# A change to a kernel

A Trainium2 kernel in Tile for eight cores. Each change is traced through the code before it is run; then its result is given, and at the end why.

## The inputs

From the reference program:

~~~python
D_MODEL = 1024
BATCH = 1
SEQ = 1024
DEPTH = 1
MIX_WIDTH = D_MODEL
POOL_WIDTH = MIX_WIDTH // 2
POOL_WINDOWS = (2, 4, 8, 16)
N_POOL_GROUPS = len(POOL_WINDOWS)
POOL_GROUP_DIM = POOL_WIDTH // N_POOL_GROUPS
ATTN_WIDTH = MIX_WIDTH - POOL_WIDTH
HEAD_DIM = 64
N_Q_HEADS = ATTN_WIDTH // HEAD_DIM
N_KV_HEADS = 2
GQA_GROUP = N_Q_HEADS // N_KV_HEADS
WINDOW = 128
BLOCK = 128
N_BUCKETS = 32
MAX_EXACT = N_BUCKETS // 2
MAX_DISTANCE = 128
IN_WIDTH = POOL_WIDTH + N_Q_HEADS * HEAD_DIM + 2 * N_KV_HEADS * HEAD_DIM
D_FF = -(-(8 * D_MODEL) // (3 * 256)) * 256
EPS = 1e-6
NEG_INF = -1e30
kernel_name = "hybrid_pool_swa_sink_t5bias_block"
_drawn_inputs = setup_float32
def setup_float32(seed: int = 0) -> dict:
    key = jax.random.key(0)
    ks = jax.random.split(key, 16)
    f32 = jnp.float32
    def w(k, shape, fan_in):
        return jax.random.normal(k, shape, f32) * (fan_in ** -0.5)
    def gain(k, shape):
        return 1.0 + 0.05 * jax.random.normal(k, shape, f32)
    return {
        "x": jax.random.normal(ks[0], (BATCH, SEQ, D_MODEL), f32),
        "g_pre_mix": gain(ks[1], (DEPTH, D_MODEL)),
        "w_in": w(ks[2], (DEPTH, D_MODEL, IN_WIDTH), D_MODEL),
        "w_pool": w(ks[3], (DEPTH, N_POOL_GROUPS, POOL_GROUP_DIM, POOL_GROUP_DIM), POOL_GROUP_DIM),
        "pool_scale": 1.0 + 0.1 * jax.random.normal(ks[4], (DEPTH, POOL_WIDTH), f32),
        "rel_bias": 0.5 * jax.random.normal(ks[5], (N_BUCKETS, N_Q_HEADS), f32),
        "sinks": 0.5 * jax.random.normal(ks[6], (DEPTH, N_Q_HEADS), f32),
        "w_out": w(ks[7], (DEPTH, MIX_WIDTH, D_MODEL), MIX_WIDTH),
        "g_post_mix": gain(ks[8], (DEPTH, D_MODEL)),
        "g_pre_ffn": gain(ks[9], (DEPTH, D_MODEL)),
        "w_gate": w(ks[10], (DEPTH, D_MODEL, D_FF), D_MODEL),
        "w_up": w(ks[11], (DEPTH, D_MODEL, D_FF), D_MODEL),
        "w_down": w(ks[12], (DEPTH, D_FF, D_MODEL), D_FF),
        "g_post_ffn": gain(ks[13], (DEPTH, D_MODEL)),
    }
def setup_float32(seed=0):
    import zlib
    import numpy as np
    out = dict(_drawn_inputs(seed))
    spreads = {}
    factors = {'sinks': 8.0}
    for name, (base, spread) in spreads.items():
        noise = np.random.default_rng([zlib.crc32(name.encode()), seed]).standard_normal(out[name].shape)
        drawn = base * np.exp(spread * noise) if base else spread * noise
        out[name] = __import__('jax').numpy.asarray(drawn.astype(out[name].dtype))
    for name, factor in factors.items():
        out[name] = (out[name] * factor).astype(out[name].dtype)
    return out
def setup_inputs():
    return {k: jnp.asarray(v).astype(jnp.bfloat16) for k, v in setup_float32(0).items()}
~~~

## The kernel

This version passes the check below.

~~~python
import math
import ml_dtypes
import numpy as np
import concourse.bass as bass
import concourse.tile as tile
from concourse import mybir
from concourse.libnrt import (
    PhysicalAddress,
    get_dma_mask_from_physical,
    logical_to_physical_core_id,
)
BF = mybir.dt.bfloat16
F32 = mybir.dt.float32
ALU = mybir.AluOpType
ACTF = mybir.ActivationFunctionType
ET = mybir.EngineType
NEG = -1e30
EPS = 1e-6
NF = 11
def input_shard_spec():
    return {
        "x": (None, ("core_a", "core_b", "hbm"), None),
        "w_gate": (None, None, "hbm"),
        "w_up": (None, None, "hbm"),
        "w_down": (None, None, "hbm"),
    }
def _bucket_onehot():
    onehot = np.zeros((32, 128), np.float32)
    for n in range(128):
        if n < 16:
            b = n
        else:
            b = min(16 + int(math.log(n / 16.0) / math.log(8.0) * 16.0), 31)
        onehot[b, 127 - n] = 1.0
    return onehot.astype(ml_dtypes.bfloat16)
def _core_table():
    p = np.arange(128)[:, None]
    n = np.arange(128)[None, :]
    t = np.full((8, 128, 2, 128), 0.0, np.float32)
    t[:, :, 0, :] = np.where(n > 127 - p, 0.0, NEG)
    t[:, :, 1, :] = np.where(n <= 127 - p, 0.0, NEG)
    t[0, :, 0, :] = NEG
    return t.astype(ml_dtypes.bfloat16)
def _band_tables():
    cur = np.zeros((8, 128, 4, 128), np.float32)
    prev = np.zeros((8, 32, 4, 128), np.float32)
    n = np.arange(128)
    for r in range(8):
        for s in range(4):
            w = (2, 4, 8, 16)[s]
            cnt = np.minimum(n + 1, w) if r == 0 else np.full(128, w)
            lag = n[None, :] - n[:, None]
            cur[r, :, s, :] = ((lag >= 0) & (lag < w)) / cnt[None, :] - (lag == 0)
            if r:
                prev[r, :, s, :] = ((lag[96:] + 128) < w) / cnt[None, :]
    return cur.astype(ml_dtypes.bfloat16), prev.astype(ml_dtypes.bfloat16)
def kernel(tc, ins, outs):
    nc = tc.nc
    out = outs[0]
    c_onehot = nc.inline_tensor(_bucket_onehot(), name="c_onehot")
    c_core = nc.inline_tensor(_core_table(), name="c_core")
    cur, prev = _band_tables()
    c_band = nc.inline_tensor(cur, name="c_band")
    c_bandp = nc.inline_tensor(prev, name="c_bandp")
    c_id = nc.inline_tensor(
        np.stack([np.eye(128), np.eye(128)[::-1]], 1).astype(ml_dtypes.bfloat16),
        name="c_id",
    )
    d_rb = nc.dram_tensor("d_rb", [256, 8], BF)
    with (
        tc.sbuf_pool(name="sb", bufs=1) as sb,
        tc.sbuf_pool(name="wk", bufs=2) as wk,
        tc.psum_pool(name="pp", bufs=8) as pp,
        tc.manual_schedule(),
    ):
        _kernel(tc, nc, ins, out, sb, wk, pp, c_onehot, c_core, c_band, c_bandp, c_id, d_rb)
def _send(tc, cc, plan, sem, acquire=None, senders=lambda r: range(8) if r == 0 else ()):
    for arm in tc.SwitchCoreId([ET.Pool], n=512):
        rank = arm.logical % 8
        base = arm.logical - rank
        for tgt, o, i in plan(rank):
            phys = logical_to_physical_core_id(base + tgt, arm.node_id_4)
            pa = PhysicalAddress.from_phys(phys)
            mask = get_dma_mask_from_physical(arm.pa.phys, phys)
            cc.remote_dma(o, i, remote_sem=sem, pid=pa.pnc, routing_id=pa.rid,
                          dma_engine_mask=mask)
        if acquire is not None:
            total = 0
            for r in senders(rank):
                ps = logical_to_physical_core_id(base + r, arm.node_id_4)
                total += bin(get_dma_mask_from_physical(ps, arm.pa.phys)).count("1")
            if total:
                cc.wait_inc(sem, total, acquire=[acquire])
def _kernel(tc, nc, ins, out, sb, wk, pp, c_onehot, c_core, c_band, c_bandp, c_id, d_rb):
    x2d = ins["x"][0]
    win = ins["w_in"][0].rearrange("(c p) n -> p c n", p=128)
    def bank(nm):
        return pp.tile([128, 512], F32, name=nm, tag="ps")
    def after(ins_, on):
        tc.add_manual_dep(
            ins_.ins, on.ins.name,
            mybir.DependencyInfo(mybir.DependencyClass.Sync, mybir.DependencyReason.DATA),
            reason="paced load")
    h2T = sb.tile([128, 2, 8, 128], BF, name="h2T")
    x2o = sb.tile([128, 2, 512], BF, name="x2o")
    rxa = sb.tile([128, 2, NF, 128], BF, name="rxa")
    rxk = sb.tile([128, 3, 128], BF, name="rxk")
    rxu = sb.tile([128, 512], BF, name="rxu")
    rxs = sb.tile([128, 2, 1], F32, name="rxs")
    gat = sb.tile([128, 2, 4, 1024], BF, name="gat")
    ids = sb.tile([128, 2, 128], BF, name="ids")
    xt = sb.tile([128, 1024], BF, name="xt")
    wkv = sb.tile([128, 8, 256], BF, name="wkv")
    wq = sb.tile([128, 8, 512], BF, name="wq")
    wu = sb.tile([128, 8, 512], BF, name="wu")
    wout = sb.tile([128, 8, 1024], BF, name="wout")
    relb = sb.tile([32, 8], BF, name="relb")
    oneh = sb.tile([32, 128], BF, name="oneh")
    gr = sb.tile([8, 128], BF, name="gr")
    gr2 = sb.tile([12, 128], BF, name="gr2")
    snk = sb.tile([128, 8], BF, name="snk")
    cm = sb.tile([128, 2, 128], BF, name="cm")
    wpl = sb.tile([128, 4, 128], BF, name="wpl")
    gpm = sb.tile([128, 1024], BF, name="gpm")
    gpf = sb.tile([128, 512], BF, name="gpf")
    wg = sb.tile([128, 8, 1408], BF, name="wg")
    wup = sb.tile([128, 8, 1408], BF, name="wup")
    wdn = sb.tile([128, 2 * NF, 512], BF, name="wdn")
    wgv = ins["w_gate"][0].rearrange("(c p) n -> p c n", p=128)
    wuv = ins["w_up"][0].rearrange("(c p) n -> p c n", p=128)
    nc.sync.dma_start(out=xt[:], in_=x2d[:, :])
    nc.scalar.dma_start(out=oneh[:], in_=c_onehot[:])
    nc.gpsimd.dma_start(out=relb[:], in_=ins["rel_bias"][:, :])
    nc.sync.dma_start(out=ids[:], in_=c_id[:])
    nc.sync.dma_start(out=wkv[:], in_=win[:, :, 1024:1280])
    nc.sync.dma_start(out=wq[:, 0:4, 0:256], in_=win[:, 0:4, 512:768])
    t_pid = nc.tensor.partition_id()
    t_tp = t_pid % 2
    aoff = [nc.tensor.snap(t_tp * (NF * 128)), nc.tensor.snap(t_tp * (-NF * 128) + NF * 128)]
    nc.gpsimd.dma_start(out=gr[:], in_=ins["g_pre_mix"][0].rearrange("(c p) -> c p", p=128))
    p_pid = nc.gpsimd.partition_id()
    bandc = sb.tile([128, 4, 128], BF, name="bandc")
    bandp = sb.tile([128, 4, 128], BF, name="bandp")
    mhalf = sb.tile([128, 1], F32, name="mhalf")
    nc.vector.memset(mhalf[:], -0.5)
    ident, anti = ids[:, 0, :], ids[:, 1, :]
    warm = sb.tile([128, 1], F32, name="warm")
    nc.scalar.activation(warm[:], mhalf[:], ACTF.Exp)
    rps = bank("rps")
    wz = sb.tile([128, 512], BF, name="wz")
    nc.vector.memset(wz[:], 0.0)
    def warm_pe(n):
        wps = bank("wps")
        for _ in range(n):
            nc.tensor.matmul(wps[:], lhsT=wz[:, 0:128], rhs=wz[:], start=True, stop=True)
    warm_pe(3)
    nc.tensor.matmul(rps[:, 0:8], lhsT=oneh[:], rhs=relb[:], start=True, stop=True)
    rb = sb.tile([128, 8], BF, name="rb")
    xms = sb.tile([128, 2, 1], F32, name="xms")
    xjk = sb.tile([128, 1024], BF, name="xjk")
    nc.scalar.activation(xjk[:, 0:512], xt[:, 0:512], ACTF.Square, scale=1.0 / 32.0, accum_out=xms[:, 0, :])
    nc.vector.scalar_tensor_tensor(xjk[:, 512:1024], xt[:, 512:1024], 1.0 / 1024.0, xt[:, 512:1024],
                                   ALU.mult, ALU.mult, accum_out=xms[:, 1, :])
    nc.vector.tensor_copy(rb[:], rps[:, 0:8])
    last = []
    circ = sb.tile([128, 128, 8], BF, name="circ")
    bias1 = sb.tile([128, 4, 2, 128], BF, name="bias1")
    def load(o, i):
        d = nc.sync.dma_start(out=o, in_=i)
        if len(last) >= 3:
            after(d, last[-3])
        last.append(d)
        return d
    nc.sync.dma_start(out=d_rb[:].rearrange("(j p) h -> p j h", j=2),
                      in_=rb[:].unsqueeze(1).to_broadcast([128, 2, 8]))
    load(wq[:, 4:8, 0:256], win[:, 4:8, 512:768])
    load(wq[:, :, 256:512], win[:, :, 768:1024])
    nc.sync.dma_start(out=circ[:], in_=bass.AP(d_rb[:].tensor, 0, [[8, 128], [1, 1024]]))
    wo = ins["w_out"][0]
    def loads1(dep):
        after(load(wu[:, :, 0:256], win[:, :, 0:256]), dep)
        load(wu[:, :, 256:512], win[:, :, 256:512])
        wo_load(2)
        wo_load(3)
        load(wout[:, 0, :], wo[0:128, :])
    def wo_load(j):
        return load(wout[:, 2 * j:2 * j + 2, :], wo[256 * j:256 * j + 256, :].rearrange("(c p) n -> p c n", p=128))
    def loads1b(dep):
        after(load(wout[:, 1, :], wo[128:256, :]), dep)
        wo_load(1)
        return loads2()
    def loads2():
        load(gpm[:], ins["g_post_mix"][:, :].to_broadcast([128, 1024]))
        ffn_cols = [(a, a + 256 if a < 1280 else 1408) for a in range(0, 1408, 256)]
        ffn_pieces = []
        for a, b in ffn_cols:
            ffn_pieces += [(wg[:, :, a:b], wgv[:, :, a:b]), (wup[:, :, a:b], wuv[:, :, a:b])]
        for p in ffn_pieces:
            load(*p)
        pid = nc.sync.partition_id()
        s_tp = pid % 2
        for half in range(2):
            for a in range(0, NF, 4):
                b = min(a + 4, NF)
                r = (s_tp * 1408 if half == 0 else s_tp * -1408 + 1408) + a * 128
                load(wdn[:, half * NF + a:half * NF + b, :],
                     ins["w_down"][0][bass.ds(r, (b - a) * 128), :].rearrange("(c p) n -> p c n", p=128))
        load(gpf[:], ins["g_post_ffn"][:, bass.ds(s_tp * 512, 512)].to_broadcast([128, 512]))
        return pid
    gkf = sb.tile([128, 20], F32, name="gkf")
    nsnk = sb.tile([128, 8], F32, name="nsnk")
    def rstd_of(early, late, nm):
        e = wk.tile([128, 1], F32, name=f"e_{nm}", tag="e_rstd", bufs=4)
        r = wk.tile([128, 1], F32, name=f"r_{nm}", tag="r_rstd", bufs=4)
        nc.gpsimd.tensor_scalar_add(e[:], early, EPS)
        nc.gpsimd.tensor_tensor(e[:], late, e[:], ALU.add)
        nc.gpsimd.tensor_tensor(r[:], e[:], mhalf[:], ALU.pow)
        return r
    def sumsq(ap, n, nm, eng="act"):
        junk = wk.tile([128, n], BF, name=f"j_{nm}", tag=f"junk_{eng}{n}")
        ms = wk.tile([128, 1], F32, name=f"ms_{nm}", tag="ms", bufs=8)
        if eng == "act":
            nc.scalar.activation(junk[:], ap, ACTF.Square, scale=1.0 / 32.0, accum_out=ms[:])
        else:
            nc.vector.scalar_tensor_tensor(junk[:], ap, 1.0 / 1024.0, ap, ALU.mult, ALU.mult,
                                           accum_out=ms[:])
        return ms
    def mkdiag(r, nm):
        diag = wk.tile([128, 128], BF, name=f"dg_{nm}", tag="diag")
        nc.vector.tensor_scalar_mul(diag[:], ident, r[:])
        return diag
    TPB = ((0, 1), (2, 3, 7), (4, 5, 6))
    def tp_pe(src, diag, nm):
        res = [bank(f"tp_{nm}{i}") for i in range(3)]
        for b, cs in enumerate(TPB):
            for j, c in enumerate(cs):
                nc.tensor.matmul(res[b][:, j * 128:(j + 1) * 128],
                                 lhsT=src[:, c * 128:(c + 1) * 128], rhs=diag[:],
                                 start=True, stop=True)
        return res
    def tp_ev(res, gsel, dst):
        for b in (0, 2):
            lo, n = TPB[b][0], len(TPB[b])
            nc.vector.tensor_tensor(
                dst[:, lo:lo + n, :], res[b][:, 0:n * 128].rearrange("p (c n) -> p c n", c=n),
                gkf[:, 8 * gsel + lo:8 * gsel + lo + n].unsqueeze(2).to_broadcast([128, n, 128]), ALU.mult)
        for j, c in enumerate(TPB[1]):
            nc.scalar.activation(dst[:, c, :], res[1][:, j * 128:(j + 1) * 128],
                                 ACTF.Copy, scale=gkf[:, 8 * gsel + c:8 * gsel + c + 1])
    hT = sb.tile([128, 8, 128], BF, name="hT")
    kvo = sb.tile([128, 3, 128], BF, name="kvo")
    qT = sb.tile([128, 4, 128], BF, name="qT")
    uN = sb.tile([128, 512], BF, name="uN")
    mixT = sb.tile([128, 8, 128], BF, name="mixT")
    def proj_q(v):
        qps = bank(f"qps{v}")
        for j in range(2):
            c = 2 * v + j
            for k in range(8):
                nc.tensor.matmul(qps[:, j * 128:(j + 1) * 128],
                                 lhsT=wq[:, k, c * 128:(c + 1) * 128],
                                 rhs=hT[:, k, :], start=(k == 0), stop=(k == 7))
        nc.scalar.activation(qT[:, 2 * v:2 * v + 2, :],
                             qps[:, 0:256].rearrange("p (a n) -> p a n", a=2), ACTF.Copy, scale=0.125)
    def proj_kv():
        kps, vps = bank("kps"), bank("vps")
        for k in range(8):
            nc.tensor.matmul(kps[:, 0:128], lhsT=wkv[:, k, 0:128], rhs=hT[:, k, :],
                             start=(k == 0), stop=(k == 7))
        for k in range(8):
            nc.tensor.matmul(vps[:, 0:128], lhsT=hT[:, k, :], rhs=wkv[:, k, 128:256],
                             start=(k == 0), stop=(k == 7))
        nc.scalar.copy(kvo[:, 0, :], kps[:, 0:128])
        nc.scalar.copy(kvo[64:128, 1, :], kps[0:64, 0:128])
        e = nc.scalar.copy(kvo[0:64, 1, :], kps[64:128, 0:128])
        nc.vector.tensor_copy(kvo[:, 2, :], vps[:, 0:128])
        _send(tc, cc, lambda r: [((r + 1) % 8, rxk[:], kvo[:])], cc.sems[8])
        return e
    def halo_wait(sem, dst):
        _send(tc, cc, lambda r: [], sem, acquire=dst, senders=lambda r: ((r - 1) % 8,))
    def proj_u(ups, j):
        for k in range(8):
            nc.tensor.matmul(ups[:, j * 256:(j + 1) * 256], lhsT=hT[:, k, :],
                             rhs=wu[:, k, j * 256:(j + 1) * 256], start=(k == 0), stop=(k == 7))
    def u_ev(ups, eng):
        e = eng(uN[:], ups[:])
        _send(tc, cc, lambda r: [((r + 1) % 8, rxu[96:128, :], uN[96:128, :])], cc.sems[12])
        return e
    def band_mm():
        bp = bank("bp")
        for s in range(4):
            nc.tensor.matmul(bp[:, s * 128:(s + 1) * 128], lhsT=uN[:, s * 128:(s + 1) * 128],
                             rhs=bandc[:, s, :], start=(s == 0), stop=False)
        for s in range(4):
            nc.tensor.matmul(bp[:, s * 128:(s + 1) * 128], lhsT=rxu[96:128, s * 128:(s + 1) * 128],
                             rhs=bandp[96:128, s, :], start=False, stop=(s == 3))
        dT = wk.tile([128, 4, 128], BF, name="dT", tag="dT")
        nc.vector.tensor_copy(dT[:], bp[:].rearrange("p (s n) -> p s n", s=4))
        return dT
    def sc_args(i):
        kv, par = i // 2, i % 2
        return kv, par, slice(par * 64, (par + 1) * 64), kv ^ par
    def scores_own(i):
        kv, par, ps, ab = sc_args(i)
        res = bank(f"sps{i}")
        h0 = 4 * kv + par
        rv = res[:].rearrange("p (a k n) -> p a k n", a=2, k=2)
        if kv:
            nc.tensor.matmul(res[:].rearrange("p (a n) -> p a n", a=2), lhsT=anti,
                             rhs=bias1[:, par:par + 3:2, :, :].rearrange("p a k n -> p a (k n)"),
                             start=True, stop=False)
        else:
            nc.tensor.matmul(rv, lhsT=anti, rhs=cm[:].unsqueeze(1).to_broadcast([128, 2, 2, 128]),
                             start=True, stop=False)
            for kb in range(2):
                nc.tensor.matmul(rv[:, :, kb, :], lhsT=anti,
                                 rhs=circ[:, :, h0:h0 + 3:2].rearrange("p n h -> p h n"),
                                 start=False, stop=False)
        for hp in range(2):
            nc.tensor.matmul(res[:, hp * 256 + 128:(hp + 1) * 256], lhsT=qT[ps, 2 * kv + hp, :],
                             rhs=kvo[ps, ab, :], start=False, stop=False)
        return res
    def scores_halo(i, res):
        kv, par, ps, ab = sc_args(i)
        for hp in range(2):
            nc.tensor.matmul(res[:, hp * 256:hp * 256 + 128], lhsT=qT[ps, 2 * kv + hp, :],
                             rhs=rxk[ps, ab, :], start=False, stop=(hp == 1))
    nsv = nsnk[:].rearrange("p (v h a) -> p v a h", h=2, a=2)
    class SM:
        pass
    def sm_new():
        o = SM()
        o.P = sb.tile([128, 8, 256], BF, name="P")
        o.m = sb.tile([128, 4, 2], F32, name="m")
        o.nm = sb.tile([128, 4, 2], F32, name="nm")
        o.es = sb.tile([128, 4, 2], F32, name="es")
        o.rs = sb.tile([128, 4, 2], F32, name="rs")
        o.PT = sb.tile([128, 4, 2, 2, 128], BF, name="PT")
        o.S = [None] * 4
        return o
    def sm_max(o, i):
        sl = o.S[i][:].rearrange("p (a n) -> p a n", a=2)
        sk = nsv[:, i // 2, i % 2, :]
        nc.vector.reduce_max(o.m[:, i, :], sl, axis=mybir.AxisListType.X)
        nc.vector.scalar_tensor_tensor(o.nm[:, i, :], o.m[:, i, :], -1.0, sk, ALU.mult, ALU.min)
        nc.gpsimd.tensor_sub(o.es[:, i, :], o.nm[:, i, :], sk)
    def sm_exp(o, i):
        for hp in range(2):
            nc.scalar.activation(o.P[:, 2 * i + hp, :], o.S[i][:, hp * 256:(hp + 1) * 256],
                                 ACTF.Exp, bias=o.nm[:, i, hp:hp + 1],
                                 accum_out=o.rs[:, i, hp:hp + 1])
        if i % 2:
            nc.scalar.activation(o.es[:, i - 1:i + 1, :], o.es[:, i - 1:i + 1, :], ACTF.Exp)
    def sm_fin(o, kv):
        rs = o.rs[:, 2 * kv:2 * kv + 2, :]
        nc.vector.tensor_add(rs, rs, o.es[:, 2 * kv:2 * kv + 2, :])
        nc.vector.reciprocal(rs, rs)
    def attn_pt(o, i, eng):
        pt = pp.tile([128, 2, 2, 128], BF, name=f"ptp{i}", tag="ps")
        for hp in range(2):
            for kb in range(2):
                nc.tensor.transpose(pt[:, kb, hp, :], o.P[:, 2 * i + hp, kb * 128:(kb + 1) * 128], ident)
        eng(o.PT[:, i], pt[:])
    mixN = sb.tile([128, 4, 2, 64], BF, name="mixN")
    def attn_pv(o, kv):
        po = pp.tile([128, 2, 2, 64], F32, name=f"po{kv}", tag="ps")
        for par in range(2):
            for hp in range(2):
                for kb in range(2):
                    nc.tensor.matmul(po[:, hp, par, :], lhsT=o.PT[:, 2 * kv + par, kb, hp, :],
                                     rhs=(rxk, kvo)[kb][:, 2, kv * 64:(kv + 1) * 64],
                                     start=(kb == 0), stop=(kb == 1))
        nc.vector.tensor_tensor(
            mixN[:, 2 * kv:2 * kv + 2, :, :], po[:],
            o.rs[:, 2 * kv:2 * kv + 2, :].rearrange("p a h -> p h a").unsqueeze(3).to_broadcast([128, 2, 2, 64]),
            ALU.mult)
    def mix_tp(kv, eng):
        tp = pp.tile([128, 2, 128], BF, name=f"mt{kv}", tag="ps")
        for c in range(2):
            nc.tensor.transpose(tp[:, c, :], mixN[:, 2 * kv + c, :, :].rearrange("p a n -> p (a n)"), ident)
        eng(mixT[:, 4 + 2 * kv:6 + 2 * kv, :], tp[:])
    def pool_mm(dT):
        mp = bank("mp")
        for s in range(4):
            nc.tensor.matmul(mp[:, s * 128:(s + 1) * 128], lhsT=wpl[:, s, :], rhs=dT[:, s, :],
                             start=True, stop=True)
        nc.vector.tensor_tensor(
            mixT[:, 0:4, :], mp[:].rearrange("p (s n) -> p s n", s=4),
            gkf[:, 16:20].unsqueeze(2).to_broadcast([128, 4, 128]), ALU.mult)
    mss = sb.tile([128, 2, 1], F32, name="mss")
    x2b = sb.tile([128, 1024], BF, name="x2b")
    aT = sb.tile([128, 2 * NF * 128], BF, name="aT")
    def at_of(p):
        return aT[:, p * NF * 128:(p + 1) * NF * 128].rearrange("p (j n) -> p j n", n=128)
    PC = ((0, 512), (512, 256), (768, 256))
    def outproj(mx, ks, pcs=(0, 1, 2)):
        for i in pcs:
            lo, n = PC[i]
            for k in ks:
                nc.tensor.matmul(mx[i][:, 0:n], lhsT=mixT[:, k, :], rhs=wout[:, k, lo:lo + n],
                                 start=(k == 4), stop=(k == 3))
    hs = [slice(0, 512), slice(512, 1024)]
    fgm = sb.tile([128, 1024], F32, name="fgm")
    mjk = sb.tile([128, 2, 512], BF, name="mjk")
    st = sb.tile([128, 3, 3], F32, name="st")
    yv = sb.tile([128, 4], F32, name="yv")
    def mid_sq(mx, h):
        lo, n = PC[h]
        nc.scalar.activation(mjk[:, 0, 0:n], mx[h][:, 0:n], ACTF.Square, scale=1.0 / 32.0,
                             accum_out=st[:, 0, h:h + 1])
    def mid_fg(mx, h):
        lo, n = PC[h]
        nc.vector.tensor_tensor(fgm[:, lo:lo + n], mx[h][:, 0:n], gpm[:, lo:lo + n], ALU.mult)
    def mid_a(h):
        lo, n = PC[h]
        nc.scalar.activation(mjk[:, 0, 0:n], fgm[:, lo:lo + n], ACTF.Square, scale=1.0 / 32.0,
                             accum_out=st[:, 1, h:h + 1])
    def mid_b(h):
        lo, n = PC[h]
        nc.vector.scalar_tensor_tensor(mjk[:, 1, 0:n], fgm[:, lo:lo + n], 1.0 / 512.0, xt[:, lo:lo + n],
                                       ALU.mult, ALU.mult, accum_out=st[:, 2, h:h + 1])
    def mid():
        em = sb.tile([128, 1], F32, name="em")
        r = sb.tile([128, 1], F32, name="r_m")
        nc.gpsimd.tensor_scalar_add(em[:], st[:, 0, 0:1], EPS)
        nc.gpsimd.tensor_tensor(em[:], st[:, 0, 1:2], em[:], ALU.add)
        nc.gpsimd.tensor_tensor(em[:], st[:, 0, 2:3], em[:], ALU.add)
        nc.gpsimd.tensor_tensor(r[:], em[:], mhalf[:], ALU.pow)
        nc.vector.reduce_sum(yv[:, 0:2], st[:, 1:3, :], axis=mybir.AxisListType.X)
        t = sb.tile([128, 512], BF, name="t_m")
        nc.scalar.activation(t[:], fgm[:, hs[1]], ACTF.Copy, scale=r[:])
        nc.vector.scalar_tensor_tensor(yv[:, 2:3], yv[:, 0:1], r[:], yv[:, 1:2], ALU.mult, ALU.add)
        nc.vector.scalar_tensor_tensor(yv[:, 3:4], yv[:, 2:3], r[:], xe[:], ALU.mult, ALU.add)
        nc.vector.tensor_scalar_max(yv[:, 3:4], yv[:, 3:4], EPS)
        ry = sb.tile([128, 1], F32, name="ry")
        nc.gpsimd.tensor_tensor(ry[:], yv[:, 3:4], mhalf[:], ALU.pow)
        nc.vector.scalar_tensor_tensor(x2b[:, hs[0]], fgm[:, hs[0]], r[:], xt[:, hs[0]], ALU.mult, ALU.add)
        dg = mkdiag(ry, "y")
        nc.vector.tensor_tensor(x2b[:, hs[1]], t[:], xt[:, hs[1]], ALU.add)
        return dg
    def mid_tp(dg):
        tp_ev(tp_pe(x2b, dg, "y"), 1, h2T[:, 0, :, :])
        _send(tc, cc, lambda r: [(r ^ 1, h2T[:, 1, :, :], h2T[:, 0, :, :])], cc.sems[0])
        _send(tc, cc, lambda r: [(t, x2o[:, r % 2, :], x2b[:, (t % 2) * 512:(t % 2) * 512 + 512])
                                 for t in (r ^ 1, r)], cc.sems[1],
              acquire=x2o[:], senders=lambda r: (r, r ^ 1))
        cc.wait_inc(cc.sems[0], 16, acquire=[h2T[:, 1, :, :]])
    def ffn_up(b, lo, hi):
        for f0 in range(lo, hi, 2):
            nf = min(2, NF - f0)
            ps = pp.tile([128, 2, 2, 128], F32, name=f"gu{b}{f0}", tag="ps")
            for gu, w in ((0, wg), (1, wup)):
                for j in range(nf):
                    for k in range(8):
                        nc.tensor.matmul(ps[:, gu, j, :],
                                         lhsT=w[:, k, (f0 + j) * 128:(f0 + j + 1) * 128],
                                         rhs=h2T[:, b, k, :], start=(k == 0), stop=(k == 7))
            sg = wk.tile([128, 2, 128], F32, name=f"sg{b}{f0}", tag="sg", bufs=3)
            nc.scalar.activation(sg[:, 0:nf, :], ps[:, 0, 0:nf, :], ACTF.Silu)
            nc.vector.tensor_tensor(at_of(b)[:, f0:f0 + nf, :], sg[:, 0:nf, :], ps[:, 1, 0:nf, :], ALU.mult)
    def ffn_ship(p, lo, hi):
        sem = cc.sems[2 + 2 * p + (lo > 0)]
        _send(tc, cc, lambda r: [(r ^ 1, rxa[:, (r % 2) ^ p, lo:hi, :], at_of(p)[:, lo:hi, :])], sem)
        cc.wait_inc(sem, 16, acquire=[rxa[:, :, lo:hi, :]])
    def ffn_down(b, fp, lo, hi):
        own = aT[:, bass.ds(aoff[b], NF * 128)]
        for j in range(lo, hi):
            src = own[:, j * 128:(j + 1) * 128] if j < NF else rxa[:, b, j - NF, :]
            nc.tensor.matmul(fp[:], lhsT=src, rhs=wdn[:, j, :],
                             start=(j == 0), stop=(j == 2 * NF - 1))
    outv = out[0].rearrange("(s b p) d -> p b s d", b=2, p=128)
    def fin_a(b, fp):
        junk = wk.tile([128, 512], BF, name=f"j_o{b}", tag="junk_act512")
        nc.scalar.activation(junk[:], fp[:], ACTF.Square, scale=1.0 / 32.0, accum_out=mss[:, b, :])
        _send(tc, cc, lambda r: [(r ^ 1, rxs[:, b, :], mss[:, b, :])], cc.sems[6 + b])
        cc.wait_inc(cc.sems[6 + b], 16, acquire=[rxs[:, b, :]])
        fg = wk.tile([128, 512], F32, name=f"fg_o{b}", tag="fg_o")
        nc.vector.tensor_tensor(fg[:], fp[:], gpf[:], ALU.mult)
        return fg
    def fin_b(b, fg, pieces, s_pid):
        r = rstd_of(mss[:, b, :], rxs[:, b, :], f"o{b}")
        n = 512 // pieces
        for i in range(pieces):
            s = slice(i * n, (i + 1) * n)
            nc.vector.scalar_tensor_tensor(gat[:, b, 0, s], fg[:, s], r[:], x2o[:, b, s],
                                           ALU.mult, ALU.add)
            def plan(rk):
                sp, tp = rk // 2, rk % 2
                return [(0, gat[:, b, sp, tp * 512 + i * n:tp * 512 + (i + 1) * n], gat[:, b, 0, s])] if rk else []
            gv = gat[:, b, :, :].rearrange("p s (t i n) -> p s t i n", t=2, i=pieces)[:, :, :, i, :]
            ov = outv[:, b].rearrange("p s (t i n) -> p s t i n", t=2, i=pieces)[:, :, :, i, :]
            _send(tc, cc, plan, cc.sems[(9 if b == 0 else 10) + i], acquire=gv,
                  senders=lambda rk: range(1, 8) if rk == 0 else ())
            with tc.If(s_pid == 0):
                if pieces == 1:
                    nc.sync.dma_start(out=outv[:, b], in_=gat[:, b, :, :])
                else:
                    for t in range(2):
                        nc.sync.dma_start(out=ov[:, :, t, :], in_=gv[:, :, t, :])
    V, A = nc.vector.tensor_copy, nc.scalar.copy
    with tc.collective(
        replica_groups=[list(range(8))],
        shared_outs=[rxk[:], rxu[96:128, :], h2T[:, 1, :, :], x2o[:], rxa[:], rxs[:], gat[:]],
        sems=13,
    ) as cc:
        xe = sb.tile([128, 1], F32, name="xe")
        r1 = sb.tile([128, 1], F32, name="r1")
        nc.gpsimd.tensor_scalar_add(xe[:], xms[:, 1, :], EPS)
        nc.gpsimd.tensor_tensor(xe[:], xms[:, 0, :], xe[:], ALU.add)
        nc.gpsimd.tensor_tensor(r1[:], xe[:], mhalf[:], ALU.pow)
        nc.gpsimd.dma_start(out=snk[:], in_=ins["sinks"][:, :].to_broadcast([128, 8]))
        nc.gpsimd.dma_start(
            out=cm[:], in_=c_core[bass.ds(p_pid, 1)].rearrange("o p s n -> (o p) s n"))
        nc.gpsimd.dma_start(out=gr2[0:8, :], in_=ins["g_pre_ffn"][0].rearrange("(c p) -> c p", p=128))
        nc.gpsimd.dma_start(out=gr2[8:12, :], in_=ins["pool_scale"][0].rearrange("(c p) -> c p", p=128))
        warm_pe(3)
        gps = bank("gps")
        nc.tensor.matmul(gps[:, 0:8], lhsT=gr[:], rhs=ident[0:8, 0:8], start=True, stop=True)
        d1 = mkdiag(r1, "x1")
        nc.vector.tensor_copy(gkf[:, 0:8], gps[:, 0:8])
        t1 = tp_pe(xt, d1, "x1")
        tp_ev(t1, 0, hT)
        warm_pe(1)
        sm = sm_new()
        loads1(proj_kv())
        proj_q(0)
        proj_q(1)
        halo_wait(cc.sems[8], rxk[:])
        nc.gpsimd.dma_start(out=bandc[:], in_=c_band[bass.ds(p_pid, 1)].rearrange("o p s n -> (o p) s n"))
        nc.gpsimd.dma_start(
            out=bandp[96:128, :, :], in_=c_bandp[bass.ds(p_pid, 1)].rearrange("o p s n -> (o p) s n"))
        nc.gpsimd.dma_start(out=wpl[:], in_=ins["w_pool"][0].rearrange("g c d -> c g d"))
        for kb in range(2):
            nc.vector.tensor_tensor(
                bias1[:, :, kb, :], circ[:, :, 4:8].rearrange("p n h -> p h n"),
                cm[:, kb, :].unsqueeze(1).to_broadcast([128, 4, 128]), ALU.add)
        for i in range(2):
            sm.S[i] = scores_own(i)
            scores_halo(i, sm.S[i])
        nc.vector.tensor_scalar_mul(nsnk[:], snk[:], -1.0)
        for i in range(2):
            sm_max(sm, i)
            sm_exp(sm, i)
        ups = bank("ups")
        proj_u(ups, 0)
        for i in range(2, 4):
            sm.S[i] = scores_own(i)
            scores_halo(i, sm.S[i])
        for i in range(2, 4):
            sm_max(sm, i)
            sm_exp(sm, i)
        gps2 = bank("gps2")
        nc.tensor.matmul(gps2[:, 0:12], lhsT=gr2[:], rhs=ident[0:12, 0:12], start=True, stop=True)
        nc.vector.tensor_copy(gkf[:, 8:20], gps2[:, 0:12])
        attn_pt(sm, 0, V)
        proj_u(ups, 1)
        s_pid = loads1b(u_ev(ups, V))
        halo_wait(cc.sems[12], rxu[96:128, :])
        attn_pt(sm, 1, V)
        sm_fin(sm, 0)
        attn_pt(sm, 2, A)
        attn_pv(sm, 0)
        attn_pt(sm, 3, V)
        mix_tp(0, V)
        sm_fin(sm, 1)
        nc.scalar.activation(warm[:], mhalf[:], ACTF.Silu)
        attn_pv(sm, 1)
        mx = [bank(f"mx{i}") for i in range(3)]
        dT = band_mm()
        outproj(mx, (4, 5))
        mix_tp(1, V)
        pool_mm(dT)
        outproj(mx, (6, 7, 0, 1, 2, 3), (0,))
        mid_fg(mx, 0)
        mid_sq(mx, 0)
        outproj(mx, (6, 7, 0, 1, 2, 3), (1,))
        mid_fg(mx, 1)
        mid_sq(mx, 1)
        mid_b(0)
        outproj(mx, (6, 7, 0, 1, 2, 3), (2,))
        mid_sq(mx, 2)
        mid_fg(mx, 2)
        for i in range(3):
            mid_a(i)
        mid_b(1)
        mid_b(2)
        warm_pe(12)
        dg = mid()
        mid_tp(dg)
        ffn_up(0, 0, 6)
        ffn_ship(0, 0, 6)
        ffn_up(1, 0, 6)
        ffn_ship(1, 0, 6)
        ffn_up(0, 6, NF)
        ffn_ship(0, 6, NF)
        ffn_up(1, 6, NF)
        ffn_ship(1, 6, NF)
        fp0 = bank("fp0")
        ffn_down(0, fp0, 0, 22)
        fp1 = bank("fp1")
        ffn_down(1, fp1, 0, 3)
        fg0 = fin_a(0, fp0)
        fin_b(0, fg0, 1, s_pid)
        ffn_down(1, fp1, 3, 22)
        fg1 = fin_a(1, fp1)
        fin_b(1, fg1, 2, s_pid)
~~~

## The check

Each version is built for the chip and then run in the instruction-level simulator with its race detector on. The run must end, and the outputs must be finite and agree with the reference within bounds. A version can fail by a data race, a semaphore race, a deadlock, NaN or inf, wrong values, a read of memory that it has not written, or a refusal by the build. The simulator fills memory that was never written with NaN and refuses most reads of bytes that still belong to an earlier tile. Tile gives a tile its slot at its first write; tiles of one tag take their slots in the order in which the code first writes them, while other ready work may be reordered; a deadlock over slots is found when the kernel is built. The race detector takes semaphore waits and drains, with what follows from them, as order. Queue order serves between TensorE's matmuls and transposes, except in the row-tile case below; on another engine it does not order a compute instruction's write after an earlier compute instruction's read, whatever the distance. It also counts as data races, when nothing orders them, two engines on one PSUM bank and 32-partition quadrant, reads included; two matmuls from different row tiles of one tiling mode into one bank and quadrant; and two Pool instructions in which different Q7 cores both read or both write the same 16 partitions, the cores being counted from each operand's start partition. A wait on an engine's compute instruction covers its earlier compute instructions. Most reads of SBUF or PSUM bytes last written under another tensor's name are refused, padding included.

## Change 1, to the kernel above

~~~diff
--- before.py
+++ after.py
@@ -74,7 +74,7 @@
         tc.manual_schedule(),
     ):
         _kernel(tc, nc, ins, out, sb, wk, pp, c_onehot, c_core, c_band, c_bandp, c_id, d_rb)
-def _send(tc, cc, plan, sem, acquire=None, senders=lambda r: range(8) if r == 0 else ()):
+def _send(tc, cc, plan, sem, acquire=None, senders=lambda r: range(8) if r == 0 else (), per=1):
     for arm in tc.SwitchCoreId([ET.Pool], n=512):
         rank = arm.logical % 8
         base = arm.logical - rank
@@ -88,9 +88,9 @@
             total = 0
             for r in senders(rank):
                 ps = logical_to_physical_core_id(base + r, arm.node_id_4)
-                total += bin(get_dma_mask_from_physical(ps, arm.pa.phys)).count("1")
+                total += per * bin(get_dma_mask_from_physical(ps, arm.pa.phys)).count("1")
             if total:
-                cc.wait_inc(sem, total, acquire=[acquire])
+                cc.wait_inc(sem, total, acquire=acquire if isinstance(acquire, list) else [acquire])
 def _kernel(tc, nc, ins, out, sb, wk, pp, c_onehot, c_core, c_band, c_bandp, c_id, d_rb):
     x2d = ins["x"][0]
     win = ins["w_in"][0].rearrange("(c p) n -> p c n", p=128)
@@ -102,11 +102,13 @@
             mybir.DependencyInfo(mybir.DependencyClass.Sync, mybir.DependencyReason.DATA),
             reason="paced load")
     h2T = sb.tile([128, 2, 8, 128], BF, name="h2T")
-    x2o = sb.tile([128, 2, 512], BF, name="x2o")
+    x2a = sb.tile([128, 8, 1024], BF, name="x2a")
     rxa = sb.tile([128, 2, NF, 128], BF, name="rxa")
     rxk = sb.tile([128, 3, 128], BF, name="rxk")
     rxu = sb.tile([128, 512], BF, name="rxu")
-    rxs = sb.tile([128, 2, 1], F32, name="rxs")
+    sc = sb.tile([128, 2, 4, 5], F32, name="sc")
+    nc.vector.memset(sc[:, :, :, 0:4], 0.0)
+    nc.vector.memset(sc[:, :, :, 4:5], EPS)
     gat = sb.tile([128, 2, 4, 1024], BF, name="gat")
     ids = sb.tile([128, 2, 128], BF, name="ids")
     xt = sb.tile([128, 1024], BF, name="xt")
@@ -387,7 +389,6 @@
         nc.vector.tensor_tensor(
             mixT[:, 0:4, :], mp[:].rearrange("p (s n) -> p s n", s=4),
             gkf[:, 16:20].unsqueeze(2).to_broadcast([128, 4, 128]), ALU.mult)
-    mss = sb.tile([128, 2, 1], F32, name="mss")
     x2b = sb.tile([128, 1024], BF, name="x2b")
     aT = sb.tile([128, 2 * NF * 128], BF, name="aT")
     def at_of(p):
@@ -441,9 +442,7 @@
     def mid_tp(dg):
         tp_ev(tp_pe(x2b, dg, "y"), 1, h2T[:, 0, :, :])
         _send(tc, cc, lambda r: [(r ^ 1, h2T[:, 1, :, :], h2T[:, 0, :, :])], cc.sems[0])
-        _send(tc, cc, lambda r: [(t, x2o[:, r % 2, :], x2b[:, (t % 2) * 512:(t % 2) * 512 + 512])
-                                 for t in (r ^ 1, r)], cc.sems[1],
-              acquire=x2o[:], senders=lambda r: (r, r ^ 1))
+        _send(tc, cc, lambda r: [(0, x2a[:, r, :], x2b[:])] if r else [], cc.sems[1])
         cc.wait_inc(cc.sems[0], 16, acquire=[h2T[:, 1, :, :]])
     def ffn_up(b, lo, hi):
         for f0 in range(lo, hi, 2):
@@ -462,45 +461,51 @@
         sem = cc.sems[2 + 2 * p + (lo > 0)]
         _send(tc, cc, lambda r: [(r ^ 1, rxa[:, (r % 2) ^ p, lo:hi, :], at_of(p)[:, lo:hi, :])], sem)
         cc.wait_inc(sem, 16, acquire=[rxa[:, :, lo:hi, :]])
-    def ffn_down(b, fp, lo, hi):
+    def ffn_down(b, fp, c0, n):
         own = aT[:, bass.ds(aoff[b], NF * 128)]
-        for j in range(lo, hi):
+        for j in range(2 * NF):
             src = own[:, j * 128:(j + 1) * 128] if j < NF else rxa[:, b, j - NF, :]
-            nc.tensor.matmul(fp[:], lhsT=src, rhs=wdn[:, j, :],
+            nc.tensor.matmul(fp[:, 0:n], lhsT=src, rhs=wdn[:, j, c0:c0 + n],
                              start=(j == 0), stop=(j == 2 * NF - 1))
     outv = out[0].rearrange("(s b p) d -> p b s d", b=2, p=128)
-    def fin_a(b, fp):
-        junk = wk.tile([128, 512], BF, name=f"j_o{b}", tag="junk_act512")
-        nc.scalar.activation(junk[:], fp[:], ACTF.Square, scale=1.0 / 32.0, accum_out=mss[:, b, :])
-        _send(tc, cc, lambda r: [(r ^ 1, rxs[:, b, :], mss[:, b, :])], cc.sems[6 + b])
-        cc.wait_inc(cc.sems[6 + b], 16, acquire=[rxs[:, b, :]])
-        fg = wk.tile([128, 512], F32, name=f"fg_o{b}", tag="fg_o")
-        nc.vector.tensor_tensor(fg[:], fp[:], gpf[:], ALU.mult)
-        return fg
-    def fin_b(b, fg, pieces, s_pid):
-        r = rstd_of(mss[:, b, :], rxs[:, b, :], f"o{b}")
-        n = 512 // pieces
-        for i in range(pieces):
-            s = slice(i * n, (i + 1) * n)
-            nc.vector.scalar_tensor_tensor(gat[:, b, 0, s], fg[:, s], r[:], x2o[:, b, s],
-                                           ALU.mult, ALU.add)
-            def plan(rk):
-                sp, tp = rk // 2, rk % 2
-                return [(0, gat[:, b, sp, tp * 512 + i * n:tp * 512 + (i + 1) * n], gat[:, b, 0, s])] if rk else []
-            gv = gat[:, b, :, :].rearrange("p s (t i n) -> p s t i n", t=2, i=pieces)[:, :, :, i, :]
-            ov = outv[:, b].rearrange("p s (t i n) -> p s t i n", t=2, i=pieces)[:, :, :, i, :]
-            _send(tc, cc, plan, cc.sems[(9 if b == 0 else 10) + i], acquire=gv,
-                  senders=lambda rk: range(1, 8) if rk == 0 else ())
-            with tc.If(s_pid == 0):
-                if pieces == 1:
-                    nc.sync.dma_start(out=outv[:, b], in_=gat[:, b, :, :])
-                else:
-                    for t in range(2):
-                        nc.sync.dma_start(out=ov[:, :, t, :], in_=gv[:, :, t, :])
+    to0 = dict(senders=lambda rk: range(1, 8) if rk == 0 else ())
+    def gcol(ap, c0, n):
+        return ap.rearrange("p (t c) -> p t c", t=2)[:, :, c0:c0 + n]
+    def grows(b, c0, n):
+        return gat[:, b, :, :].rearrange("p s (t c) -> p s t c", t=2)[:, :, :, c0:c0 + n]
+    def fin_sq(b, i, fp, n):
+        junk = wk.tile([128, 512], BF, name=f"j_o{b}{i}", tag="junk_act512")
+        nc.scalar.activation(junk[:, 0:n], fp[:, 0:n], ACTF.Square, scale=1.0 / 32.0,
+                             accum_out=sc[:, b, 0, i:i + 1])
+    def fin_fg(b, fp, c0, n):
+        nc.vector.tensor_tensor(gat[:, b, 0, c0:c0 + n], fp[:, 0:n], gpf[:, c0:c0 + n], ALU.mult)
+    def p_sc(b, i):
+        return lambda rk: [(0, sc[:, b, rk // 2, 2 * (rk % 2) + i:2 * (rk % 2) + i + 1],
+                            sc[:, b, 0, i:i + 1])] if rk else []
+    def p_fg(b, c0, n):
+        return lambda rk: [(0, gat[:, b, rk // 2, (rk % 2) * 512 + c0:(rk % 2) * 512 + c0 + n],
+                            gat[:, b, 0, c0:c0 + n])] if rk else []
+    def fin_r(b):
+        es = sb.tile([128, 4], F32, name=f"fe{b}")
+        rs = sb.tile([128, 4], F32, name=f"fr{b}")
+        nc.vector.reduce_sum(es[:], sc[:, b, :, :], axis=mybir.AxisListType.X)
+        nc.gpsimd.tensor_tensor(rs[:], es[:], mhalf[:].to_broadcast([128, 4]), ALU.pow)
+        return rs
+    def fin_out(b, rs, c0, n):
+        for s in range(4):
+            g = gcol(gat[:, b, s, :], c0, n)
+            x = gcol(x2a[:, 2 * s + b, :] if s or b else x2b[:], c0, n)
+            if s % 2:
+                nc.scalar.activation(g, g, ACTF.Copy, scale=rs[:, s:s + 1])
+                nc.vector.tensor_tensor(g, g, x, ALU.add)
+            else:
+                nc.vector.scalar_tensor_tensor(g, g, rs[:, s:s + 1], x, ALU.mult, ALU.add)
+        for s in range(4):
+            nc.sync.dma_start(out=gcol(outv[:, b, s, :], c0, n), in_=gcol(gat[:, b, s, :], c0, n))
     V, A = nc.vector.tensor_copy, nc.scalar.copy
     with tc.collective(
         replica_groups=[list(range(8))],
-        shared_outs=[rxk[:], rxu[96:128, :], h2T[:, 1, :, :], x2o[:], rxa[:], rxs[:], gat[:]],
+        shared_outs=[rxk[:], rxu[96:128, :], h2T[:, 1, :, :], x2a[:, 1:8, :], rxa[:], sc[:, :, :, 0:4], gat[:]],
         sems=13,
     ) as cc:
         xe = sb.tile([128, 1], F32, name="xe")
@@ -554,7 +559,7 @@
         nc.vector.tensor_copy(gkf[:, 8:20], gps2[:, 0:12])
         attn_pt(sm, 0, V)
         proj_u(ups, 1)
-        s_pid = loads1b(u_ev(ups, V))
+        loads1b(u_ev(ups, V))
         halo_wait(cc.sems[12], rxu[96:128, :])
         attn_pt(sm, 1, V)
         sm_fin(sm, 0)
@@ -587,6 +592,7 @@
         warm_pe(12)
         dg = mid()
         mid_tp(dg)
+        pid = nc.partition_id([ET.DVE, ET.Activation, ET.Pool, ET.SP])
         ffn_up(0, 0, 6)
         ffn_ship(0, 0, 6)
         ffn_up(1, 0, 6)
@@ -596,11 +602,30 @@
         ffn_up(1, 6, NF)
         ffn_ship(1, 6, NF)
         fp0 = bank("fp0")
-        ffn_down(0, fp0, 0, 22)
-        fp1 = bank("fp1")
-        ffn_down(1, fp1, 0, 3)
-        fg0 = fin_a(0, fp0)
-        fin_b(0, fg0, 1, s_pid)
-        ffn_down(1, fp1, 3, 22)
-        fg1 = fin_a(1, fp1)
-        fin_b(1, fg1, 2, s_pid)
+        ffn_down(0, fp0, 0, 512)
+        fp1a = bank("fp1a")
+        ffn_down(1, fp1a, 0, 256)
+        fin_sq(0, 0, fp0, 512)
+        fin_fg(0, fp0, 0, 512)
+        _send(tc, cc, lambda rk: p_sc(0, 0)(rk) + p_fg(0, 0, 512)(rk), cc.sems[6])
+        _send(tc, cc, lambda rk: [], cc.sems[1], acquire=x2a[:, 1:8, :], **to0)
+        _send(tc, cc, lambda rk: [], cc.sems[6], acquire=[gat[:, 0], sc[:, 0, :, 0:4]], per=2, **to0)
+        with tc.If(pid == 0):
+            fin_out(0, fin_r(0), 0, 512)
+        fp1b = bank("fp1b")
+        ffn_down(1, fp1b, 256, 256)
+        fin_sq(1, 0, fp1a, 256)
+        fin_fg(1, fp1a, 0, 256)
+        _send(tc, cc, lambda rk: p_sc(1, 0)(rk) + p_fg(1, 0, 256)(rk), cc.sems[7])
+        fin_sq(1, 1, fp1b, 256)
+        _send(tc, cc, p_sc(1, 1), cc.sems[9])
+        fin_fg(1, fp1b, 256, 256)
+        _send(tc, cc, p_fg(1, 256, 256), cc.sems[10])
+        _send(tc, cc, lambda rk: [], cc.sems[7], acquire=[grows(1, 0, 256), sc[:, 1, :, 0:4:2]], per=2, **to0)
+        _send(tc, cc, lambda rk: [], cc.sems[9], acquire=sc[:, 1, :, 1:4:2], **to0)
+        with tc.If(pid == 0):
+            r1o = fin_r(1)
+            fin_out(1, r1o, 0, 256)
+        _send(tc, cc, lambda rk: [], cc.sems[10], acquire=grows(1, 256, 256), **to0)
+        with tc.If(pid == 0):
+            fin_out(1, r1o, 256, 256)
~~~

### Trace

1. The hunks in order:
- `_send` gains `per` and accepts a list for `acquire`.
- `x2o` becomes `x2a` [128,8,1024]; `rxs` and `mss` become `sc` [128,2,4,5] F32 with two memsets.
- `mid_tp` sends all of `x2b` to core 0 on sems[1], with no wait there.
- `ffn_down` takes a column range over all 22 chunks.
- `fin_a` and `fin_b` become `fin_sq`, `fin_fg`, `fin_r` and `fin_out`.
- `shared_outs` follows the new tiles, and a four-engine `pid` is added.
- The tail uses sems 6, 7, 9, 10 and 1, banks fp0, fp1a and fp1b, and three `tc.If(pid == 0)` blocks.

2. Does SBUF still hold everything? Bytes per partition:
- h2T 4096, x2a 16384, rxa 5632, rxk 768, rxu 1024, sc 160, gat 16384: 44448.
- ids 512, xt 2048, wkv 4096, wq 8192, wu 8192, wout 16384: 83872.
- Small constants 832, cm 512, wpl 1024, gpm 2048, gpf 1024: 89312.
- wg, wup and wdn are 22528 each: 156896.
- From the bands to nsnk (bandc, bandp, wz, xjk, circ, bias1, small ones): 166368.
- hT, kvo, qT, uN, mixT: 173280. P, PT, statistics, mixN: 182624.
- x2b, aT, fgm, mjk, the mid tiles, xe, r1, fe and fr: about 197856.
- wk: junk 2048, diag 512, dT 2048, sg 3072: 205536. The `fg_o` tag is gone.

The Trainium skill's SBUF page gives about 208 KiB usable, which is 212992. About 7.4 KB remain, so it fits.

3. Who writes `sc` before `fin_r` reads it? On core 0, `memset(sc[:, :, :, 0:4], 0.0)` and the EPS memset cover all 40 words. For b=0 only i=0 is sent. Row s gets column 0 from rank 2s and column 2 from rank 2s+1, while columns 1 and 3 stay zero and column 4 is EPS. For b=1, i=0 and i=1 fill columns 0..3. Row 0, column 0 or 1 is core 0's own `accum_out`. The sum is therefore the mean square (scale 1/32 squared is 1/1024) plus EPS. Correct and initialised.

4. Could a remote write to `sc` on core 0 beat the zero memset? The memset precedes `tc.collective` in program order, and `sc[:, :, :, 0:4]` is named in `shared_outs`, the form under which peers learn that a region is ready. Column 4 is outside the shared range, and no peer writes it: the largest index is 2*1+1=3.

5. Semaphore counts. sems[6]: ranks 1..7 each send two DMAs, `p_sc(0, 0)` and `p_fg(0, 0, 512)`. The wait is per=2 times the mask bits over range(1, 8), hence the full count. sems[7]: again two DMAs per rank and per=2. sems[9], sems[10] and sems[1]: one DMA per rank and per=1. Each has one wait for its total, so no subset of increments can meet it. On ranks 1..7 `senders` is empty, `total` is 0 and no peer's DMA increments these semaphores. The DMA page's warning about partial counts does not bite, because only the full sum is awaited.

6. The removed waits: `x2o` on sems[1], `rxs` on sems[6+b], and the gathers on 9, 10 and 11. Their readers are gone. The new reader of `x2a` is `fin_out`, and `acquire=x2a[:, 1:8, :]` stands before the first If. Index 2s+b is read only when `s or b`, so slice 0, never written, is never read; s=0, b=0 takes `x2b`.

7. Do the rows and columns match? Rank r owns token block r, and `outv` block (s,b) is 2s+b, so `x2a[:, 2 * s + b, :]` is the right residual at full width. `p_fg` places rank rk at row rk//2, column (rk%2)*512+c0. With c0=256, n=256, rank 7 writes row 3, columns 768..1023. `gcol` with t=2 selects [c0,c0+n) and 512+[c0,c0+n), the same columns. For b=1 the pieces 0..255 and 256..511 tile each half. Scaling uses `rs[:, s:s + 1]`. Rounding the F32 product to bf16 in `gat` before scaling adds one bf16 rounding, small beside the existing bf16 output.

8. Is `gat` raced on core 0? The first b=1 output reads and rewrites columns 0..255 of each half; late sems[10] writes land in 256..511 of each half. They are disjoint. For columns 0..255 the wait acquires `grows(1, 0, 256)`, and for the rest `grows(1, 256, 256)`. b=0 acquires all of `gat[:, 0]`. In-place operations have identical input and output patterns. On other ranks the send source `gat[:, b, 0, ...]` is not rewritten, since `fin_out` runs only when pid is 0.

9. Does `fin_r(1)` have all statistics? It reads `sc[:, 1, :, :]` after sems[7] acquires columns 0:4:2 and sems[9] acquires 1:4:2. The local `fin_sq` outputs come from ScalarE and are tracked by tile. Complete.

10. PSUM. fp0, fp1a and fp1b are separate tiles of tag "ps" with eight slots, and the twelve `gu` tiles before them are all drained by Silu and the product. ScalarE and VectorE both read fp0, a same-bank pair that is serialised by dependencies. Matmuls write `fp[:, 0:n]` from `wdn[:, j, c0:c0 + n]`, 22 chunks with start at 0 and stop at 21. The old split of `ffn_down(1)` at chunk 3 is no longer needed.

11. Deadlock? Core 0's Pool waits for sems[1] and sems[6] after its own `ffn_ship` sends; its later plans are empty for rk=0. Other ranks need nothing further from core 0 and send unconditionally. No cycle.

12. Operands and branches. Inside the Ifs run VectorE, ScalarE, Pool and SP, exactly the engines of `nc.partition_id([...])`; TensorE work stays outside. Pool's pow reads SBUF `es` and a broadcast `mhalf`, no PSUM. The copy with an AP scale matches `tp_ev`. DMA patterns on SBUF keep partitions in dim 0. `r1o` is written in one If and read in that If and the next, under the same condition, so never unwritten. How the builder carries a tile across two Ifs is not shown in the printed lines.

13. Weighing: counts, indices, space and ordering all close. The riskiest new access is `fin_r` reading `sc`, closed by the memsets and the sems[6], [7] and [9] acquires. The leftover risk is builder behaviour around multi-engine Ifs. A pass is forecast.

Verdict before the run: it passes the check (chance of passing: 77 in 100).

### Result

The version passed the check.

## Why change 1 passed

A near version failed with a data race:

~~~text
concourse.bass_interp.WorkerRaceCondition: Worker process crashed during simulation: 1 (exit code 1)
Worker 1 raised bass_rust.RaceCondition: Multi-core race on sc_110: prior op issued by core 7, current op issued by core 0 (detected on core 0)
READ(sc_110) without proper synchronization with prior op WRITE(sc_110) that updates collective_6_88 to 8, but this READ only waited on collective_6_88 >= 0.
[cut]
~~~

From that version to this one:

~~~diff
--- before.py
+++ after.py
@@ -75,5 +75,5 @@
     ):
         _kernel(tc, nc, ins, out, sb, wk, pp, c_onehot, c_core, c_band, c_bandp, c_id, d_rb)
-def _send(tc, cc, plan, sem, acquire=None, senders=lambda r: range(8) if r == 0 else ()):
+def _send(tc, cc, plan, sem, acquire=None, senders=lambda r: range(8) if r == 0 else (), per=1):
     for arm in tc.SwitchCoreId([ET.Pool], n=512):
         rank = arm.logical % 8
@@ -89,7 +89,7 @@
             for r in senders(rank):
                 ps = logical_to_physical_core_id(base + r, arm.node_id_4)
-                total += bin(get_dma_mask_from_physical(ps, arm.pa.phys)).count("1")
+                total += per * bin(get_dma_mask_from_physical(ps, arm.pa.phys)).count("1")
             if total:
-                cc.wait_inc(sem, total, acquire=[acquire])
+                cc.wait_inc(sem, total, acquire=acquire if isinstance(acquire, list) else [acquire])
 def _kernel(tc, nc, ins, out, sb, wk, pp, c_onehot, c_core, c_band, c_bandp, c_id, d_rb):
     x2d = ins["x"][0]
@@ -610,5 +610,5 @@
         _send(tc, cc, lambda rk: p_sc(0, 0)(rk) + p_fg(0, 0, 512)(rk), cc.sems[6])
         _send(tc, cc, lambda rk: [], cc.sems[1], acquire=x2a[:, 1:8, :], **to0)
-        _send(tc, cc, lambda rk: [], cc.sems[6], acquire=gat[:, 0], **to0)
+        _send(tc, cc, lambda rk: [], cc.sems[6], acquire=[gat[:, 0], sc[:, 0, :, 0:4]], per=2, **to0)
         with tc.If(pid == 0):
             fin_out(0, fin_r(0), 0, 512)
@@ -622,6 +622,6 @@
         fin_fg(1, fp1b, 256, 256)
         _send(tc, cc, p_fg(1, 256, 256), cc.sems[10])
-        _send(tc, cc, lambda rk: [], cc.sems[7], acquire=grows(1, 0, 256), **to0)
-        _send(tc, cc, lambda rk: [], cc.sems[9], acquire=sc[:, 1, :, 0:4], **to0)
+        _send(tc, cc, lambda rk: [], cc.sems[7], acquire=[grows(1, 0, 256), sc[:, 1, :, 0:4:2]], per=2, **to0)
+        _send(tc, cc, lambda rk: [], cc.sems[9], acquire=sc[:, 1, :, 1:4:2], **to0)
         with tc.If(pid == 0):
             r1o = fin_r(1)
~~~

The weakest place is `fin_r(0)`. Its `reduce_sum` on core 0 reads `sc[:, b, :, :]`, which seven peers write.

By the settled tool fact, `cc.wait_inc` without `block_collective=True` holds no engine. Later accesses to the buffers in `acquire=` wait for the count; a read of a buffer left out gets no wait from it. The near version's call on `cc.sems[6]` had `acquire=gat[:, 0]`, so the `sc` read carried no wait. The message says this: the read "only waited on collective_6_88 >= 0" after core 7's write. The slot is likely `cc.sems[6]`, and the reader likely `fin_r(0)`.

This version lists `[gat[:, 0], sc[:, 0, :, 0:4]]`. `per=2` matches the two DMAs that each rank sends through `p_sc(0, 0)(rk) + p_fg(0, 0, 512)(rk)`. Without it the total is half, which a mix of early arrivals can meet.

The b=1 tail is matched the same way. Columns `0:4:2` of `sc` travel on `cc.sems[7]` with a `gat` piece, again `per=2`. Columns `1:4:2` travel alone on `cc.sems[9]`. The near version tied all four columns to `cc.sems[9]` (not run as a separate failure).

On a chip. No chip run of this version is shown, and a pass in the simulator leaves that open.

The trace in hindsight. The forecast was right. Steps 5, 6, 8, 9 and 13 decide it: the totals match the DMAs sent, and every remotely written buffer read later is acquired on its own slot. The acquire that the near version lacked, `sc[:, 0, :, 0:4]` on `cc.sems[6]`, is touched only in step 13.

Step 11 is false in "Core 0's Pool waits for sems[1] and sems[6]". Without `block_collective=True` these calls execute nothing on Pool; later accesses to `x2a`, `gat` and `sc` wait. The absence of a cycle still holds.

Step 4's "the form under which peers learn that a region is ready" rests on a guess. The result shows no race there in the simulator. Step 12's doubt about `r1o` across two Ifs is settled: the build accepts it. Step 2's bytes recount to 205536, leaving about 7,300 under about 212,800.

To carry over. When a second remote DMA is put on one collective semaphore, check that the announced total counts both and that `acquire=` names both destinations, since a buffer left out is read with no wait.
